# A change to a kernel

A Trainium2 kernel in raw Bass. Each change is traced through the code before it is run; then its result is given, and at the end why.

## The inputs

From the reference program:

~~~python
D_MODEL = 1024
BATCH = 1
SEQ = 256
DEPTH = 2
GRID_W = 64
CTX_LEN = 256
HEAD_DIM = 64
MIX_WIDTH = D_MODEL
A_HEADS = MIX_WIDTH // (2 * HEAD_DIM)
A_WIDTH = A_HEADS * HEAD_DIM
DECAY_LORA = 64
ICLR_LORA = 64
GATE_LORA = 128
B_HEADS = MIX_WIDTH // (2 * HEAD_DIM)
B_KV_HEADS = 2
WINDOW = 128
BLOCK = 128
C_HEADS = MIX_WIDTH // (2 * HEAD_DIM)
NA_KH = 8
NA_KW = 16
NA_QC = 16
NA_KC = 32
D_HEADS = MIX_WIDTH // (2 * HEAD_DIM)
D_KV_HEADS = 2
D_FF = 4 * D_MODEL
ROPE_BASE = 10000.0
NORM_EPS = 1e-6
GN_EPS = 64e-5
NEG_INF = -1e30
ATTN_SCALE = HEAD_DIM ** -0.5
N_EVEN = (DEPTH + 1) // 2
N_ODD = DEPTH // 2
A_IN = 3 * A_WIDTH + 2 * DECAY_LORA + 2 * ICLR_LORA + GATE_LORA
B_IN = (B_HEADS + 2 * B_KV_HEADS) * HEAD_DIM
C_IN = 3 * C_HEADS * HEAD_DIM
D_IN = (D_HEADS + 2 * D_KV_HEADS) * HEAD_DIM
EVEN_IN = A_IN + B_IN
ODD_IN = C_IN + D_IN
DEPTH_2 = 1
NSA_HEADS = 8
NSA_KV_GROUPS = 2
NSA_GROUP = NSA_HEADS // NSA_KV_GROUPS
NSA_HEAD_DIM = 64
ROPE_THETA = 500000.0
def setup_inputs(seed=0):
    out = dict(first_inputs(seed))
    for name, value in second_inputs(seed + 1).items():
        if name != "x":
            out[name + "_2"] = value
    return out
def setup_inputs(seed=0):
    import zlib
    import numpy as np
    out = dict(_drawn_inputs(seed))
    spreads = {}
    factors = {'a_w2': 8.0,
     'a_a0': 4.377,
     'a_gn_w': 3.195,
     'a_gn_b': 6.48,
     'b_sink': 8.0,
     'd_q_gain': 8.0,
     'd_k_gain': 8.0,
     'norm_mix_w_2': 4.207,
     'cmp_pe_k_2': 64.0,
     'cmp_pe_v_2': 64.0,
     'ret_gn_w_2': 8.0,
     'norm_ffn_w_2': 13.117,
     'ffn_conv_b_2': 26.881,
     'norm_final_w_2': 7.788,
     'c_rpb': 3.006}
    for name, (base, spread) in spreads.items():
        noise = np.random.default_rng([zlib.crc32(name.encode()), seed]).standard_normal(out[name].shape)
        drawn = base * np.exp(spread * noise) if base else spread * noise
        out[name] = jnp.asarray(drawn.astype(out[name].dtype))
    for name, factor in factors.items():
        out[name] = (out[name] * factor).astype(out[name].dtype)
    return out
~~~

## The kernel

This version passes the check below. Parts that the changes do not touch are left out, as marked.

~~~python
def program(nc, I, C, out):
    import math
    import concourse.bass as bass
    from concourse import mybir
    from contextlib import ExitStack
    F32, F32R = mybir.dt.float32, mybir.dt.float32r
    ALU = mybir.AluOpType
    ACT = mybir.ActivationFunctionType
    AX = mybir.AxisListType
    MUL, ADD, SUB, MAX = ALU.mult, ALU.add, ALU.subtract, ALU.max
    ctx = ExitStack()
    AREA = 53200
    WIN = []
    with ExitStack() as under:
        for i in range(AREA // 2048):
            WIN.append(under.enter_context(nc.sbuf_tensor(f"window{i}", [128, 2048], F32R)))
        under.enter_context(nc.sbuf_tensor("beyond", [128, AREA - len(WIN) * 2048], F32R))
        over_extra = under.enter_context(nc.sbuf_tensor("window_extra", [128, 2048], F32R))
    arena = ctx.enter_context(nc.sbuf_tensor("arena", [128, AREA], F32))
    extra = ctx.enter_context(nc.sbuf_tensor("extra", [128, 3584], F32))
# ... lines 21 to 28 left out
        def tick(self, *points, by=1):
            self.n += by
            for p in points:
                p.of, p.value = self, self.n
            return self.h, by
# ... lines 34 to 38 left out
        def then_inc(self, sem, by):
            return self
        def matmul(self, *a, **k):
            return self
        def wait_ge(self, sem, value):
            return self
# ... lines 45 to 52 left out
        def tick(self, *points):
            return self.done.tick(*points)
        def last(self):
            return self.done.now()
        def mark(self, point):
            point.of, point.value = self.done, self.done.n
        def wait_ge(self, *points):
            if isinstance(self.e, Stub):
                return
            far = {}
            for p in points:
                if p is not None and p.value > max(self.seen.get(p.of, 0), far.get(p.of, 0)):
                    far[p.of] = p.value
                assert p is None or p.of is not None
            for c, v in far.items():
                self.e.wait_ge(c.h, v)
                self.seen[c] = v
    pe, ve, sc, gp, sp = Line("tensor_done"), Line("vector_done"), Line("scalar_done"), Line("pool_done"), Line("sync_done")
    ENG = [pe, ve, sc, gp]
    table = {}
    def at(*key):
        return table.setdefault(key, Point())
# ... lines 75 to 79 left out
    def stage(name):
        return [at("stage", name, q) for q in ENG]
# ... lines 82 to 101 left out
    def rr(a, dt=None):
        of_extra = a.tensor.name == extra_name
        size = 3584 if of_extra else AREA
        c = a.offset % size
        span = sum((n - 1) * step for step, n in list(a.ap)[1:])
        assert c // 2048 == (c + span) // 2048 < (1 if of_extra else len(WIN)), (c, span)
        w = (over_extra if of_extra else WIN[c // 2048])[:, :]
        if dt is not None:
            w = w.bitcast(dt)
        ap = [list(x) for x in a.ap]
        ap[0][0] = w.ap[0][0]
        return bass.AP(tensor=w.tensor, offset=(a.offset // size) * 2048 + c % 2048, ap=ap)
# ... lines 114 to 117 left out
    XT, XH = sb(8, 512), sb(8, 512)
    X = Pair(XH, XT)
# ... lines 120 to 128 left out
    GB = sb(2, 1024)
    VC = sb(512)
    MOD = [sb(48, 2), sb(48, 2)]
    DER = sb(8, 8, 2)
    SSQ = sb(4, 2)
    RS = sb(4, 4)
# ... lines 135 to 142 left out
    plan = []
    def step(*a):
        plan.append(a)
# ... lines 146 to 150 left out
    def take(*key):
        assert idle, "no bank"
        b, before = idle.pop(0)
        assert key not in uses, key
        uses[key] = Use(b, before)
    def give(*key):
        u = uses[key]
        idle.append((u.b, u.empty))
    def bank(*key):
        return uses[key]
# ... lines 161 to 167 left out
    early = []
    chunks = {}
# ... lines 170 to 189 left out
    def chunk(key, parts, n, nk, whole=False):
        w = chunks[key] = Chunk(key, parts, n, nk, whole)
        v = w.ap[:, 0:n].rearrange("p (k f) -> p k f", k=nk)
        step("load", key)
        if whole:
# ... lines 195 to 209 stand in the diff
    def cols_of(key, W, pieces, nk=8):
        tot = sum(n for _, n in pieces)
        def parts(r):
# ... lines 213 to 219 left out
    def run(*gens):
        gens, over = list(gens), object()
# ... lines 222 to 228 left out
    def staggered_(gens):
        going, gens = [], list(gens)
# ... lines 231 to 258 left out
    def rows(ap):
# ... lines 260 to 318 left out
    norms = {}
    class Norm:
        def __init__(self, gain, shift, of, points, made=()):
            self.gain, self.shift, self.of, self.points, self.made = gain, shift, of, points, made
    def normed(T, k, before=None):
        if before:
            step("residual", T, k)
        yield
        step("square", T, k)
        yield
        step("scale rows", T, k)
        yield
        for q in (0, 4):
            take("x", T, k, q)
            step("x", T, k, q)
            give("x", T, k, q)
        yield
        for q in (0, 4):
            step("x hi", T, k, q)
        yield
        for q in (0, 4):
            step("x lo", T, k, q)
        yield
    def rows_of(k, q):
        return H[:, k, q * 128:q * 128 + 512].rearrange("p (a b) -> p a b", a=4)
# ... lines 344 to 350 stand in the diff
            step("spread", key, half)
            give("spread", key, half)
# ... lines 353 to 359 left out
    outs = {}
    class Out:
        def __init__(self, parts, x, ntok, O, points, ready, add, gate, then):
            self.parts, self.x, self.ntok, self.O, self.points, self.ready = parts, x, ntok, O, points, ready
            self.add, self.gate, self.then = add, gate, then
# ... lines 365 to 371 stand in the diff
                step("root table")
            for m in range(ntok):
                take("out", name, c, m)
            for y, (W, k0, x0, nk) in enumerate(parts):
                cols(("out", name, c, y), W, c * 512, 512, k0, nk)
                if c == 0 or y < len(parts) - 2:
                    step("out", name, c, y, tuple(range(ntok)))
# ... lines 379 to 407 stand in the diff
                next(g, None)
    at_x = lambda i: (lambda f, s: DER[:, i, f, s:s + 1], lambda f, s: MOD[i][:, f, s:s + 1])
    ff_x = lambda i, d: (lambda f, s: DER[:, d, f, s:s + 1], lambda f, s: MOD[i][:, 24 + f, s:s + 1])
# ... lines 411 to 423 left out
    for n, _ in enumerate(modulation(0, 0, 8)):
# ... lines 425 to 438 left out
    xr = x_ready("m0", range(4))
# ... lines 440 to 498 left out
    def attend(S, ready=lambda i: True):
# ... lines 500 to 578 left out
    NCH = 4
# ... lines 580 to 597 left out
    for _ in range(LANES):
# ... lines 599 to 602 left out
        z.X, z.B = [spare_or_new(NCH, 64) for _ in range(2)]
        lanes.append(z)
    wide = [extra[:, i * 1024:i * 1024 + 1024] for i in range(3)]
# ... lines 606 to 625 left out
    def unit(p, d, half):
# ... lines 627 to 671 left out
        for _ in range(4 * n):
# ... lines 673 to 796 left out
    out_proj("mix0", [(I["w_out"][0], k, k, 4) for k in (4, 0)], OP, 4, O_e, (), {k: [at("part o", k)] for k in range(8)}, gate=True,
             then=[normed("f0", k, True) for k in range(4)])
    xr = x_ready("f0", range(4))
    step("end", "mix0")
# ... lines 801 to 807 stand in the diff
        F.n, F.nt, F.xr, F.start = n, nt, xr, points
        F.h1 = Pair(sb_aligned(nt, n), sb_aligned(nt, n))
        F.O = sb(ntok, 1024)
        step("gate", i, 5)
        for part in range(32 // nt):
            if part:
                step("end", ("ff1 read", i))
# ... lines 815 to 827 stand in the diff
                    step("ff1 half", i, 1, (0, 1, 2, 3))
                if not first:
                    take("ff1", i, part, j)
                step("ff1", i, part, j)
                give("ff1", i, part, j)
                later.append(j)
                if len(later) > 2:
                    step("ff1 part", i, part, later.pop(0))
                if part == 0 and j == 3:
                    run(gate_rows_(i, 5, ntok // 2, []))
            for j in later:
                step("ff1 part", i, part, j)
            step("end", ("ff1", i, part))
            parts = fours(I["w_ff2"][i], part * nt, nt)
            end = part == 32 // nt - 1
# ... lines 843 to 858 stand in the diff
    OT_o = sb_aligned(8, 256)
    m_c = top[0]
    Rx_o, cosx_o, sinx_o, cmask, flipm = sb(128), sb(256), sb(256), sb(256), sb(128)
    bias = sb(2, 8, 256)
    rp = I["c_rpb"]
    bias_pairs = []
    for qt in range(2):
        for rq in range(2):
            for h in range(8):
                src = bass.AP(tensor=rp.tensor, offset=rp.offset + (h * 15 + 7 - (2 * qt + rq)) * 31 + 15 - 63,
                              ap=[[1, 64], [31, 4], [1, 64]])
# ... lines 870 to 906 stand in the diff
            take("qC", j)
# ... lines 908 to 975 left out
    norms["f1"] = Norm(*ff_x(1, 3), "mix1", [*stage("odd parts")], [at("gain", 3)])
    out_proj("mix1", fours(I["w_out"][1], 0, 8), OP_o, 2, O_o, (), {k: [at("part o odd", k // 2 * 2)] for k in range(8)}, gate=True,
             then=[normed("f1", k, True) for k in range(2)])
# ... lines 979 to 985 stand in the diff
    W_2 = I["w_in_2"][0]
    oN, oNh = sb_aligned(4, 256), sb(4, 256)
    ga = sb(2, 2048)
    qr, kr, vr, gr = sb(4, 256), sb(4, 256), sb(2, 1024), sb(2, 1024)
# ... lines 990 to 992 left out
    caus, identn = sb_within(128), sb_within(128)
# ... lines 994 to 1000 stand in the diff
            cols((nm, j, y), W_2, c0 + j * 512, 512, y * 4, 4)
# ... lines 1002 to 1011 stand in the diff
        take("qN", j)
# ... lines 1013 to 1016 left out
    for nm in ("kcv", "ksw"):
# ... lines 1018 to 1052 left out
        for nm in ("kc", "vc"):
# ... lines 1054 to 1089 left out
        for nm, c0 in (("qr", 1304), ("kr", 1816)):
# ... lines 1091 to 1098 left out
        for nm, c0, n in (("vr", 2328, 2), ("gr", 3352, 2), ("ga", 4376, 4)):
# ... lines 1100 to 1163 left out
    for n, _ in enumerate(branch("ret", I["w_ret_branch_2"][0], 8)):
# ... lines 1165 to 1186 left out
    later = []
# ... lines 1188 to 1213 left out
    def keys(e, q, p, d):
# ... lines 1215 to 1222 left out
    def scaled(e, q, p, d):
# ... lines 1224 to 1229 left out
        e.tensor_tensor(ka, ka, sg, MUL).then_inc(*q.tick(at("scaled", p, d)))
    def rotated(e, q, p, d):
        ar = AR[p % 2][d]
        q.wait_ge(q.last(), at("exps", p, d))
# ... lines 1234 to 1236 left out
    def gate_points(name, m):
        i, part = {"mix0": (0, 2), "mix1": (1, 2)}.get(name) or (name[1], 5)
        return [at("spread", ("gate", i, part, m // 2), h) for h in range(2)]
    def tensor(e):
# ... lines 1241 to 1245 left out
        def fm(w, f0, x, s, u, *points, last=False):
            pe.wait_ge(w.ready, u.before, *points)
            for k in range(w.nk):
                i = split_product(u.b[:, s], [a[:, k, f0:f0 + 128] for a in (w.v.hi, w.v.lo)], [a[:, k, s] for a in (x.hi, x.lo)],
                                  k == 0, k == w.nk - 1)
            i.then_inc(*pe.tick(u.full, *([w.used] if last else [])))
        def tm(w, x, m, u, *points, last=False):
            pe.wait_ge(w.ready, u.before, *points)
            for k in range(w.nk):
                i = split_product(u.b[:, 0:256], [a[:, k, m * 128:m * 128 + 128] for a in (x.hi, x.lo)],
                                  [a[:, k, 0:256] for a in (w.v.hi, w.v.lo)], k == 0, k == w.nk - 1)
            i.then_inc(*pe.tick(u.full, *([w.used] if last else [])))
        def fm_half(ws, x, us, h, fs, points):
# ... lines 1259 to 1265 stand in the diff
                if h:
                    i.then_inc(*pe.tick(us[f].full, *([w.used] if f % 2 else [])))
        N256, N512 = slice(0, 256), slice(0, 512)
# ... lines 1269 to 1292 left out
        def norm_x(T, k, q):
# ... lines 1294 to 1298 left out
        def spread(key, half):
# ... lines 1300 to 1305 left out
        def wide(w, x, x0, m, u, first, stop, *points, last=False):
            pe.wait_ge(w.ready, u.before, *points)
            for k in range(w.nk):
                i = split_product(u.b[:, :], [a[:, x0 + k, m * 128:m * 128 + 128] for a in (x.hi, x.lo)],
                                  [a[:, k, :] for a in (w.v.hi, w.v.lo)], first and k == 0, stop and k == w.nk - 1)
            if stop:
                i.then_inc(*pe.tick(u.full, *([w.used] if last else [])))
            elif last:
                i.then_inc(*pe.tick(w.used))
# ... lines 1315 to 1366 left out
        def scores(S, i):
            a, it = sets[S], sets[S].items[i]
            us = [bank("scores", S, i, h) for h in range(2)]
# ... lines 1370 to 1406 left out
        def of_unit(p, d, half):
            c0 = half * NCH
# ... lines 1409 to 1412 left out
        def unit_grams(*u):
# ... lines 1414 to 1422 left out
        def unit_lt(*u):
# ... lines 1424 to 1506 left out
        def ff1(i, part, j):
            F = ffs[i]
            if not (F.n == 512 and part == 0 and j < 4):
# ... lines 1510 to 1518 stand in the diff
            else:
                turned_back(bank("vD", 1), 4, PT0, at("vD rows"))
        def qC_(j):
            fm(chunks["qC", j // 2], (j % 2) * 128, X, N256, bank("qC", j), last=j % 2)
# ... lines 1523 to 1529 stand in the diff
            e.matmul(u.b[:, 0:n], bones, SQ[x % 3][:, 0:n], start=True, stop=True).then_inc(*pe.tick(u.full))
        def qN_(j):
            fm(chunks["qN", j // 2], (j % 2) * 128, X, N256, bank("qN", j), last=j % 2)
# ... lines 1533 to 1564 left out
                                     start=k == 0, stop=k == 1)
            t.then_inc(*pe.tick(u.full))
# ... lines 1567 to 1573 stand in the diff
            e.matmul(u.b[:, 0:256], kr[:, h, 0:128], qr[:, h, :], start=True, stop=True)
            e.matmul(u.b[:, 256:384], kr[:, h, 128:256], qr[:, h, 128:256], start=True, stop=True).then_inc(*pe.tick(u.full))
# ... lines 1576 to 1607 left out
        steps = {"vc 0": lambda: vc(0), "vc 1": lambda: vc(1), "mod": mod, "turn": turn, "x": norm_x, "spread": spread, "out": out,
# ... lines 1609 to 1621 left out
    def vector(e):
# ... lines 1623 to 1634 left out
        def turn(i, g):
            u, n = bank("turn", i, g), slice(8 * g, 8 * g + 8)
            b_ada = col("b_ada" + str(i), 8 * g, 8).rearrange("p (r f) -> p f r", f=2).unsqueeze(3).to_broadcast([128, 2, 4, 2])
            ve.wait_ge(ve.last(), u.full)
            e.tensor_tensor(MOD[i][:, n, :].rearrange("p (r f) s -> p f r s", f=2), u.b[:, 0:16].rearrange("p (f r s) -> p f r s", f=2, r=4),
# ... lines 1640 to 1645 stand in the diff
        def gain(d):
            i, g, part = gain_of[d]
# ... lines 1648 to 1651 left out
        def gate(i, part):
# ... lines 1653 to 1657 left out
        def spread(key, half):
            u, dst = bank("spread", key, half), spreads[key][1]
            if half:
                ve.wait_ge(ve.last(), u.full)
                e.tensor_copy(dst[:, 512:1024], u.b[:, :]).then_inc(*ve.tick(u.empty, at("spread", key, 1)))
        def inverse(k, *rooted):
            ve.wait_ge(ve.last(), at(*rooted))
            e.reciprocal(RS[:, k, 2:3], RS[:, k, 1:2]).then_inc(*ve.tick(at("inv", *rooted)))
# ... lines 1666 to 1672 stand in the diff
                return
            ve.wait_ge(ve.last(), u.full, *p.points)
            for j in range(4):
# ... lines 1676 to 1678 left out
                if p.shift:
                    e.tensor_scalar(o, i, g, p.shift(j, s), MUL, ADD).then_inc(*ve.tick(*last))
# ... lines 1681 to 1689 stand in the diff
            ve.wait_ge(ve.last(), *p.points)
            e.scalar_tensor_tensor(out=H[:, k, :], in0=outs[p.of].O[:, k, :], scalar=RS[:, k, 2:3], in1=H[:, k, :], op0=MUL,
# ... lines 1692 to 1713 stand in the diff
            ve.wait_ge(ve.last())
            e.tensor_scalar(mu0, mu0, -1.0, 1.0, MUL, ADD).then_inc(*ve.tick(at("mu0")))
# ... lines 1716 to 1730 left out
        def round_masks():
            ve.wait_ge(ve.last(), at("even consts"))
            e.tensor_copy(rr(identb), ident).then_inc(*ve.tick())
            ve.wait_ge(ve.last())
            e.tensor_copy(rr(wmask), wmask).then_inc(*ve.tick(at("wmask")))
# ... lines 1736 to 1753 left out
            e.tensor_tensor(x, x, tmp, ADD).then_inc(*ve.tick(at("rotated", name)))
# ... lines 1755 to 1804 left out
        def unit_grams(p, d, half):
# ... lines 1806 to 1817 left out
        def unit_out(p, d, half):
            b, c0 = bank("out", p, d, half), half * NCH
# ... lines 1820 to 1927 left out
        def ff1(i, part, j):
# ... lines 1929 to 1941 left out
                e.tensor_copy(qD[:, j, :], u.b[:, 0:256]).then_inc(*ve.tick(u.empty, at("qD", j)))
# ... lines 1943 to 1946 left out
                e.tensor_copy(vD, u.b[:, :].rearrange("p (k f) -> p k f", k=4)).then_inc(*ve.tick(u.empty, at("vD")))
# ... lines 1948 to 1960 left out
                e.tensor_copy(vC[:, k, :], u.b[:, :]).then_inc(*ve.tick(u.empty, at("vC")))
# ... lines 1962 to 1973 left out
        def part_o_odd(k):
            lo, hi = [a[:, k:k + 2, :] for a in (OP_o.lo, OP_o.hi)]
# ... lines 1976 to 2063 left out
        def ret_turn(i, q):
            u = bank("ret turned", i, q)
            hi, lo = [a[:, q:q + 4, i * 128:i * 128 + 128] for a in (oT.hi, oT.lo)]
# ... lines 2067 to 2069 left out
        def z_turn_(c):
            u = bank("z turned", c)
            hi, lo = [a[:, 2 * c:2 * c + 2, :].rearrange("p a b -> p (a b)") for a in (zT.hi, zT.lo)]
            ve.wait_ge(ve.last(), at("z rounded", c))
            e.tensor_tensor(rr(lo), u.b[:, :], rr(hi, F32), SUB).then_inc(*ve.tick(u.empty, at("z lo", c)))
# ... lines 2075 to 2087 left out
        def gated(j):
            if j >= 22:
                lo, hi = [a[:, j - 22, :] for a in (aT.lo, aT.hi)]
                ve.wait_ge(ve.last(), at("gated hi", j))
                e.tensor_tensor(rr(lo), lo, rr(hi, F32), SUB).then_inc(*ve.tick(at("gated", j - 22)))
        def final(k):
# ... lines 2094 to 2096 left out
            ve.wait_ge(ve.last(), at("final root", k))
            e.reciprocal(r, b).then_inc(*ve.tick())
            ve.wait_ge(ve.last(), at("spread", ("final",), 0))
# ... lines 2100 to 2106 stand in the diff
                 "unit out": unit_out, "unit states": unit_states, "prep norm": prep_norm, "prep recip": prep_recip,
                 "prep decay": prep_decay, "prep exps": prep_exps, "prep scale": prep_scale, "prep last": prep_last,
                 "prep rk": prep_rk, "prep bonus": prep_bonus, "chain": chain_, "gn mean": gn_mean, "gn recip": gn_recip,
# ... lines 2110 to 2119 left out
    def scalar(e):
# ... lines 2121 to 2124 left out
        def load_h(n):
            c = landed_h
            sc.wait_ge(*(stage("recurrence") if n else ()))
            e.dma_start(H[:, 0:2, :], I["x"][0].rearrange("(t p) d -> p t d", p=128)).then_inc(*c.tick(by=16))
            e.dma_start(H[:, 2:4, :], I["ctx"][0].rearrange("(t p) d -> p t d", p=128)).then_inc(*c.tick(at("h", n), by=16))
# ... lines 2130 to 2132 left out
        def load(count, point, parts):
# ... lines 2134 to 2144 left out
        def split(key):
            w = chunks[key]
            sc.wait_ge(sc.last(), w.landed, *w.high_free)
            copy(rr(w.high), w.ap[:, 0:w.n]).then_inc(*sc.tick(w.rounded))
        def spread(key, half):
            u, dst = bank("spread", key, half), spreads[key][1]
            if not half:
                sc.wait_ge(sc.last(), u.full, *spreads[key][2])
                copy(dst[:, 0:512], u.b[:, :]).then_inc(*sc.tick(u.empty, at("spread", key, 0)))
        def square(T, k):
            p = norms[T]
            sc.wait_ge(sc.last(), *([at("residual", T, k)] if p.of else []), *p.points)
# ... lines 2157 to 2165 stand in the diff
            e.activation(RS[:, k, 1:2], SSQ[:, k, 1:2], ACT.Sqrt, scale=1.0 / 1024, bias=RS[:, k, 3:4]).then_inc(*sc.tick(at("res root", T, k)))
        def root_table():
            sc.wait_ge(sc.last(), at("eps"))
            e.activation(spare_root, eps, ACT.Sqrt).then_inc(*sc.tick())
        def norm_x(T, k, q):
# ... lines 2171 to 2174 left out
            for j in range(4, 8):
                sc.wait_ge(sc.last())
                e.activation(X.lo[:, j, k * 128:k * 128 + 128], u.b[:, (j - 4) * 128:(j - 4) * 128 + 128], ACT.Identity,
                             scale=p.gain(j, s), bias=p.shift(j, s) if p.shift else 0.0).then_inc(
                    *sc.tick(*([u.empty, at("x raw", T, k, 4)] if j == 7 else [])))
        def x_hi(T, k, q):
            lo, hi = [a[:, q:q + 4, k * 128:k * 128 + 128] for a in (X.lo, X.hi)]
            sc.wait_ge(sc.last(), at("x raw", T, k, q))
            copy(rr(hi), lo).then_inc(*sc.tick(at("x hi", T, k, q)))
        def out_block(name, c, m):
            p, u, s = outs[name], bank("out", name, c, m), slice(c * 512, c * 512 + 512)
            if p.gate:
                sc.wait_ge(sc.last(), at("out sum", name, c, m) if p.add else u.full)
                e.activation(JUNK[:, s], p.O[:, m, s] if p.add else u.b[:, :], ACT.Square, accum_out=SSQ[:, m, c:c + 1]).then_inc(
                    *sc.tick(at("out square", name, c, m), at("out squares", name, m)))
            elif not p.add and (c + m) % 2 == 0:
                sc.wait_ge(sc.last(), u.full, *p.points)
                copy(p.O[:, m, s], u.b[:, :]).then_inc(*sc.tick(u.empty, at("out copied", name, c, m)))
# ... lines 2193 to 2236 left out
        def unit_grams(*u):
# ... lines 2238 to 2245 left out
        def unit_lt(*u):
# ... lines 2247 to 2298 left out
        def ff1(i, part, j):
# ... lines 2300 to 2337 left out
        def part_o_odd(k):
            lo, hi = [a[:, k:k + 2, :] for a in (OP_o.lo, OP_o.hi)]
# ... lines 2340 to 2393 left out
        def ret_turn(i, q):
            u = bank("ret turned", i, q)
            hi = oT.hi[:, q:q + 4, i * 128:i * 128 + 128]
            sc.wait_ge(sc.last(), u.full)
            copy(rr(hi), u.b[:, :].rearrange("p (a c) -> p a c", a=4)).then_inc(*sc.tick(at("ret rounded", i, q)))
        def z_turn_(c):
            u = bank("z turned", c)
            sc.wait_ge(sc.last(), u.full)
            copy(rr(zT.hi[:, 2 * c:2 * c + 2, :].rearrange("p a b -> p (a b)")), u.b[:, :]).then_inc(*sc.tick(at("z rounded", c)))
        def up(j):
# ... lines 2404 to 2406 left out
            e.activation(a, u.b[:, 0:256], ACT.Identity, scale=col("ffn_conv_w_2", 88 + j), bias=col("ffn_conv_b_2", j)).then_inc(
                *sc.tick(at("conv 2", j)))
        def gated(j):
            if j < 22:
                sc.wait_ge(sc.last(), at("conv", j))
                e.activation(aT.lo[:, j, :], U[j % 4], ACT.Silu).then_inc(*sc.tick(at("silu u", j)))
            else:
                sc.wait_ge(sc.last(), at("gate u", j))
                copy(rr(aT.hi[:, j - 22, :]), aT.lo[:, j - 22, :]).then_inc(*sc.tick(at("gated hi", j)))
        def final(k):
            a = tiny[:, 4 * k:4 * k + 1]
            sc.wait_ge(sc.last(), at("final h", k))
            e.activation(junkf, H[:, k, :], ACT.Square, accum_out=a).then_inc(*sc.tick(at("final squared", k)))
# ... lines 2420 to 2426 stand in the diff
                 "prep squares": prep_squares, "prep norm": prep_norm, "prep v": prep_v, "prep lora": prep_lora,
                 "prep decay": prep_decay, "prep exps": prep_exps, "gn squares": gn_squares, "gn var": gn_var,
# ... lines 2429 to 2431 left out
                 "ret square": ret_square, "ret norm": lambda: (sc.wait_ge(sc.last()),
                                                               e.activation(a1, a1, ACT.Sqrt, scale=1.0 / 256, bias=eps).then_inc(*sc.tick(at("ret root")))),
# ... lines 2434 to 2438 left out
    def gpsimd(e):
        gp.begin(e)
        def unit_grams(*u):
            z, before = lane_of[u]
            (p, d, half), free = u, [at("unit free", *before)] if before else stage("even")
            gp.wait_ge(gp.last(), at("recurrence consts"), *free)
            for l in (1, 2):
                gp.wait_ge(gp.last(), at("l", *u))
                level(z, d, l).then_inc(*gp.tick(at("level", *u, l)))
            gp.wait_ge(gp.last(), at("r", *u))
            e.tensor_tensor(z.G[:, :, 1], z.G[:, :, 1], tri[:, d:d + 1, 1, :].to_broadcast([128, NCH, 64]), MUL).then_inc(
                *gp.tick(at("r masked", *u)))
            gp.wait_ge(gp.last(), at("k", *u))
            e.tensor_tensor(z.K, z.K, tri[:, d:d + 1].to_broadcast([128, NCH, 2, 64]), MUL).then_inc(*gp.tick(at("k masked", *u)))
        def level(z, d, l):
            return e.tensor_tensor(z.L[l % 2], z.G[:, :, 0], lvl[:, 1 - d, l:l + 1, :].to_broadcast([128, NCH, 64]), MUL)
        def unit_lt(p, d, half, l):
# ... lines 2456 to 2461 stand in the diff
            gp.wait_ge(gp.last())
            e.tensor_tensor(rr(OT_e[:, k, :]), OT_e[:, k, :], rr(OP.hi[:, k, :], F32), SUB).then_inc(*gp.tick(at("part o", k)))
        def ff1(i, part, j):
            F, a = ffs[i], ffs[i].h1.lo[:, j, :]
            if F.n == 256 and j % 2:
                gp.wait_ge(gp.last(), at("relu", i, part, j))
                e.tensor_tensor(a, a, a, MUL).then_inc(*gp.tick(at("relu2", i, part, j)))
        def mask_bias():
            for qt in range(2):
                gp.wait_ge(gp.last(), at("odd consts"), at("bias"))
                e.tensor_tensor(bias[:, qt, :, :], bias[:, qt, :, :], cmask.unsqueeze(1).to_broadcast([128, 8, 256]), ADD).then_inc(
                    *gp.tick(at("bias masked")))
        def ret_gates():
            for i in range(2):
                gp.wait_ge(gp.last(), at("gr"), at("spread", ("ret",), 0), at("spread", ("ret",), 1))
                e.tensor_tensor(gr[:, i, :], gr[:, i, :], gwr, MUL).then_inc(*gp.tick(at("gw gated", i)))
        def up(j):
            if j >= 22:
                a = aT.lo[:, j - 22, :]
# ... lines 2481 to 2487 stand in the diff
            if name in steps:
                steps[name](*a)
    landed_first, landed_columns, landed_h, landed_even, landed_units, landed_odd, landed_bias, landed_ret, landed_second, landed_decay, stored = [
        landing(x) for x in ("first", "columns", "h", "even", "units", "odd", "bias", "ret", "second", "decay", "stores")]
    def sync(e):
        sp.begin(e)
        def load(count, point, parts):
# ... lines 2495 to 2516 left out
        steps = {"first columns": first_columns, "load": ring, "recurrence start": recurrence_start, "load bias": load_bias,
# ... lines 2518 to 2525 left out
    block = ctx.enter_context(nc.Block())
# ... lines 2527 to 2532 left out
def tables():
# ... lines 2534 to 2537 left out
    T = {"ident": np.eye(128), "bones": np.kron(np.eye(2), np.ones((64, 64)))}
# ... lines 2539 to 2547 left out
    inv = f(10000.0) ** (-np.arange(16, dtype=f) / f(16))
# ... lines 2549 to 2554 left out
    inv = np.power(f(500000.0), -np.arange(8, dtype=f) / f(8))
# ... lines 2556 to 2562 left out
    inv = np.power(f(10000.0), -np.arange(64, dtype=f) / f(64))
# ... lines 2564 to 2604 left out
def kernel(**inputs):
# ... lines 2606 to 2610 left out
    arrays, I, C = {}, {}, {}
    for name in _INS:
        a = np.ascontiguousarray(inputs[name])
        arrays["in_" + name] = a
        I[name] = nc.dram_tensor("in_" + name, a.shape, mybir.dt.float32, kind="ExternalInput").ap()
    for name, a in tables().items():
        arrays["t_" + name] = a
        C[name] = nc.dram_tensor("t_" + name, a.shape, mybir.dt.float32, kind="ExternalInput").ap()
# ... lines 2619 to 2622 left out
~~~

## The check

Each version is built for the chip and then run in the instruction-level simulator with its race detector on. The run must end, and the outputs must be finite and agree with the reference within bounds. A version can fail by a data race, a semaphore race, a deadlock, NaN or inf, wrong values, a read of memory that it has not written, or a refusal by the build. The simulator fills memory that was never written with NaN and refuses most reads of bytes that still belong to an earlier tile. The race detector takes semaphore waits and drains, with what follows from them, as order. Queue order serves between TensorE's matmuls and transposes, except in the row-tile case below; on another engine it does not order a compute instruction's write after an earlier compute instruction's read, whatever the distance. It also counts as data races, when nothing orders them, two engines on one PSUM bank and 32-partition quadrant, reads included; two matmuls from different row tiles of one tiling mode into one bank and quadrant; and two Pool instructions in which different Q7 cores both read or both write the same 16 partitions, the cores being counted from each operand's start partition. A wait on an engine's compute instruction covers its earlier compute instructions. Most reads of SBUF or PSUM bytes last written under another tensor's name are refused, padding included.

## Change 1, to the kernel above

~~~diff
--- before.py
+++ after.py
@@ -195,15 +195,17 @@
             w.v, w.ready = v, w.landed
         else:
             w.v = Pair(w.high.rearrange("p (k f) -> p k f", k=nk), v)
+            w.pool = False
             if not early:
                 step("split", key)
             else:
-                plan.insert(early.pop(0), ("split", key))
-                early[:] = [n + 1 for n in early]
+                n, w.pool = early.pop(0)
+                plan.insert(n, ("split", key))
+                early[:] = [(n + 1, q) for n, q in early]
         if not early or whole and len(early) == 1:
             here()
     def here():
-        early[:] = [len(plan)]
+        early[:] = [(len(plan), False)]
     def cols(key, W, c0, n, k0=0, nk=8, whole=False):
         src = W[k0 * 128:(k0 + nk) * 128, c0:c0 + n].rearrange("(k p) f -> p k f", p=128)
         chunk(key, lambda r: [(r[:, 0:nk * n].rearrange("p (k f) -> p k f", k=nk), src)], nk * n, nk, whole)
@@ -344,7 +346,7 @@
     def scaled_rows(k, q):
         return XH[:, q:q + 4, k * 128:k * 128 + 128]
     def x_ready(T, ks):
-        return [at("x lo", T, k, 4) for k in ks]
+        return [at("x lo", T, k, q) for k in ks for q in (0, 4)]
     def spread_(key):
         for half in range(2):
             take("spread", key, half)
@@ -365,7 +367,7 @@
     trailing = []
     def fours(W, k0, nk, x0=0):
         return [(W, k0 + k, x0 + k, min(4, nk - k)) for k in range(0, nk, 4)]
-    def out_proj(name, parts, x, ntok, O, points=(), ready=None, add=False, gate=False, then=(), ahead=None):
+    def out_proj(name, parts, x, ntok, O, points=(), ready=None, add=False, gate=False, then=()):
         outs[name] = Out(parts, x, ntok, O, points, ready, add, gate, then)
         for c in range(2):
             if c and (then or not gate):
@@ -379,29 +381,37 @@
                 elif y == len(parts) - 1:
                     for m in range(ntok):
                         step("out", name, c, y - 1, (m,))
-                        if then and m > 1:
-                            next(then[m - 2])
+                        last, before = [then[i:i + 1] if i >= 0 else () for i in (m - 1, m - 2)]
+                        on_by(before, 1)
+                        on_by(last, 1)
+                        on_by(before, 2)
                         step("out", name, c, y, (m,))
-                        if then and m > 1:
-                            next(then[m - 2])
-                            next(then[m - 2])
-                        if ahead and m == ntok - 1:
-                            ahead()
                         step("out block", name, c, m)
+                        on_by(last, 1)
+                        if gate:
+                            step("out gate", name, c, m)
                         give("out", name, c, m)
-                        if then:
-                            last = then[m - 1] if m == ntok - 1 else iter(())
-                            next(last, None)
-                            for _ in range(3):
-                                next(then[m])
-                                next(last, None)
-                            if m == ntok // 2 - 1:
-                                early.append(len(plan))
+                        on_by(then[m:m + 1], 1)
+                        if then and not m:
+                            early.append((len(plan), True))
             if c == 0:
                 for m in range(ntok):
                     step("out block", name, c, m)
+                    if gate:
+                        step("out gate", name, c, m)
                     give("out", name, c, m)
-        trailing[:] = then[-1:]
+        trailing[:] = [ends(*then[-2:])] if then else []
+    def on_by(gens, n):
+        for g in gens:
+            for _ in range(n):
+                next(g)
+    def ends(a, b):
+        on_by([a, b, a, a, b], 1)
+        yield
+        on_by([b], 1)
+        yield
+        on_by([b], 2)
+        yield
     def trail(n=3):
         for _ in range(n):
             for g in trailing:
@@ -801,7 +811,7 @@
     top[0] = m_layer
     gains(1, "g_pre_mix", 1, 2)
     ffs = {}
-    def ffn(i, ntok, xr, T, norm_gain, norm_shift, points, ahead=None):
+    def ffn(i, ntok, xr, T, norm_gain, norm_shift, points):
         n = ntok * 128
         nt = 8192 // n
         F = ffs[i] = Buffers()
@@ -815,13 +825,17 @@
             later = []
             for j in range(nt):
                 first = n == 512 and part == 0 and j < 4
+                if j == 0 and n == 256:
+                    trail()
                 if j % 2 == 0 and not (first and j):
                     for y in (0, 1) if first else (j // 2,):
                         cols(("ff1", i, part, y), I["w_ff1"][i], (part * nt + 2 * y) * 128, 256)
                 if first and j == 0:
                     for f in range(4):
                         take("ff1", i, 0, f)
-                    step("ff1 half", i, 0, (0, 1, 2))
+                    step("ff1 half", i, 0, (0,))
+                    trail(1)
+                    step("ff1 half", i, 0, (1, 2))
                     trail(1)
                     step("ff1 half", i, 0, (3,))
                     trail()
@@ -843,16 +857,9 @@
             if end:
                 norms[T] = Norm(norm_gain, norm_shift, ("ff2", i, part), [*stage(("ff1", i, part))])
             out_proj(("ff2", i, part), parts, F.h1, ntok, F.O, (), {j: [at("ff1 part", i, part, j)] for j in range(nt)},
-                     part > 0, end, then=[normed(T, k, True) for k in range(ntok)] if end else (), ahead=ahead if end else None)
+                     part > 0, end, then=[normed(T, k, True) for k in range(ntok)] if end else ())
         return x_ready(T, range(ntok))
-    W_o, odd_x = I["w_in_odd"][0], x_ready("m1", range(4))
-    def local_values():
-        for k in range(4):
-            take("vC", k)
-        for y in range(2):
-            cols(("vC", y), W_o, 1024, 512, y * 4, 4)
-        step("vC", 0, 0)
-    ffn(0, 4, xr, "m1", lambda f, s: DER[:, 2, f, s:s + 1], lambda f, s: MOD[1][:, f, s:s + 1], [*stage("mix0")], local_values)
+    xr = ffn(0, 4, xr, "m1", lambda f, s: DER[:, 2, f, s:s + 1], lambda f, s: MOD[1][:, f, s:s + 1], [*stage("mix0")])
     norms["m1"].made = [at("gain", 2)]
     step("end", "ff0")
     top[0] = m_layer
@@ -870,37 +877,41 @@
                 bias_pairs.append((bias[rq * 64:rq * 64 + 64, qt, h, :].rearrange("p (a b) -> p a b", a=4), src))
     qC, kC, vC = sb(4, 256), sb(4, 512), sb(4, 512)
     qD, kD, vD = sb(4, 256), sb(2, 512), sb(4, 128)
-    for k in range(4):
-        if k:
-            step("vC", 0, k)
-        if k == 1:
-            trail()
-        step("vC", 1, k)
-        give("vC", k)
-    bias_loads = iter(range(0, len(bias_pairs), 4))
+    W_o = I["w_in_odd"][0]
+    odd_x = xr
     for j in range(4):
         if j % 2 == 0:
             cols(("qD", j // 2), W_o, 1536 + j * 128, 256)
         take("qD", j)
         step("qD", j)
         give("qD", j)
-        step("load bias", next(bias_loads))
+        trail((1, 0, 1, 1)[j])
     cols(("kD",), W_o, 2048, 128)
     take("kD")
     step("kD")
     give("kD")
-    step("load bias", next(bias_loads))
     cols(("vD",), W_o, 2176, 128)
-    for part in range(2):
-        take("vD", part)
-        step("vD", part)
-        give("vD", part)
-        step("load bias", next(bias_loads))
+    take("vD", 0)
+    step("vD", 0)
+    give("vD", 0)
+    take("vD", 1)
+    step("vD", 1)
+    give("vD", 1)
     step("odd start")
     back()
     c_done = []
+    bias_loads = iter(range(0, len(bias_pairs), 4))
     def c_proj():
-        step("load bias", next(bias_loads))
+        for k in range(4):
+            take("vC", k)
+        for y in range(2):
+            cols(("vC", y), W_o, 1024, 512, y * 4, 4)
+            for k in range(4):
+                step("vC", y, k)
+                if y:
+                    give("vC", k)
+                step("load bias", next(bias_loads))
+                yield
         for j in range(4):
             if j % 2 == 0:
                 cols(("qC", j // 2), W_o, j * 128, 256)
@@ -979,7 +990,6 @@
     xr = x_ready("f1", range(2))
     step("end", "mix1")
     top[0] = m_layer
-    trail()
     xr = ffn(1, 2, xr, "m2", lambda f, s: col("norm_mix_w_2", f), None, [*stage("mix1")])
     step("end", "ff1")
     top[0] = m_layer
@@ -994,7 +1004,7 @@
     w2k, w2v = sb(2, 128), sb(2, 64)
     qN, KCV, KSW = sb(4, 256), sb(2, 2, 256), sb(2, 2, 256)
     second_x = xr
-    def values_gates(nm, j, c0, between=lambda: None):
+    def values_gates(nm, j, c0, between):
         for k in range(2):
             take(nm, j, k)
         for y in range(2):
@@ -1002,10 +1012,12 @@
         for k in range(2):
             for y in range(2):
                 step("vg", nm, j, y, k)
-                if not k and not y:
+                if not k:
                     between()
             give(nm, j, k)
-    values_gates("vr", 0, 2328, trail)
+    trail(1)
+    values_gates("vr", 0, 2328, lambda: trail(1))
+    trail()
     for j in range(4):
         if j % 2 == 0:
             cols(("qN", j // 2), W_2, j * 128, 256)
@@ -1259,7 +1271,7 @@
             s = slice(256 * h, 256 * h + 256)
             for f in fs:
                 w, f0 = ws[f // 2], f % 2 * 128
-                pe.wait_ge(w.ready, us[f].before, *points[2 * h:2 * h + 2])
+                pe.wait_ge(w.ready, us[f].before, *points[4 * h:4 * h + 4])
                 for k in range(8):
                     i = split_product(us[f].b[:, s], [a[:, k, f0:f0 + 128] for a in (w.v.hi, w.v.lo)],
                                       [a[:, k, s] for a in (x.hi, x.lo)], k == 0, k == 7)
@@ -1510,9 +1522,9 @@
                 fm(chunks["ff1", i, part, j // 2], (j % 2) * 128, X, slice(0, F.n), bank("ff1", i, part, j),
                    *(F.xr if part == 0 else ()), last=j % 2)
         def qD_(j):
-            fm(chunks["qD", j // 2], (j % 2) * 128, X, N256, bank("qD", j), last=j % 2)
+            fm(chunks["qD", j // 2], (j % 2) * 128, X, N256, bank("qD", j), *odd_x[:4], last=j % 2)
         def kD_():
-            fm(chunks["kD",], 0, X, N512, bank("kD"), last=True)
+            fm(chunks["kD",], 0, X, N512, bank("kD"), *odd_x, last=True)
         def vD_(part):
             if part == 0:
                 fm(chunks["vD",], 0, X, N512, bank("vD", 0), last=True)
@@ -1523,7 +1535,7 @@
         def kC_(j):
             fm(chunks["kC", j // 2], (j % 2) * 128, X, N512, bank("kC", j), last=j % 2)
         def vC_(y, k):
-            wide(chunks["vC", y], X, 4 * y, k, bank("vC", k), y == 0, y == 1, odd_x[k], last=k == 3)
+            wide(chunks["vC", y], X, 4 * y, k, bank("vC", k), y == 0, y == 1, last=k == 3)
         def d_sums(x):
             u, n = bank("d sums", x), d_parts[x][2]
             pe.wait_ge(u.before, at("d squares", x))
@@ -1567,7 +1579,7 @@
         def qkr(nm, j):
             fm(chunks[nm, j // 2], (j % 2) * 128, X, N256, bank(nm, j), last=j % 2)
         def vg(nm, j, y, k):
-            wide(chunks[nm, j, y], X, 4 * y, k, bank(nm, j, k), y == 0, y == 1, second_x[k], last=k == 1)
+            wide(chunks[nm, j, y], X, 4 * y, k, bank(nm, j, k), y == 0, y == 1, *second_x[2 * k:2 * k + 2], last=k == 1)
         def ret_s(h):
             u = bank("ret s", h)
             pe.wait_ge(u.before, *stage("second attention"))
@@ -1640,6 +1652,8 @@
                             b_ada, ADD).then_inc(*ve.tick(u.empty))
         def split(key):
             w = chunks[key]
+            if w.pool:
+                return
             raw = w.ap[:, 0:w.n]
             ve.wait_ge(ve.last(), w.rounded)
             e.tensor_tensor(rr(raw), raw, rr(w.high, F32), SUB).then_inc(*ve.tick(w.ready))
@@ -1666,7 +1680,8 @@
         def scale_rows(T, k):
             inverse(k, "root", T, k)
             ve.wait_ge(ve.last(), *norms[T].points)
-            e.tensor_scalar(scaled_rows(k, 0), rows_of(k, 0), RS[:, k, 2:3], None, MUL).then_inc(*ve.tick(at("scaled rows", T, k, 0)))
+            for q in (0, 4):
+                e.tensor_scalar(scaled_rows(k, q), rows_of(k, q), RS[:, k, 2:3], None, MUL).then_inc(*ve.tick(at("scaled rows", T, k, q)))
         def norm_x(T, k, q):
             p, u, s = norms[T], bank("x", T, k, q), 0 if k < 2 else 1
             if q:
@@ -1681,9 +1696,10 @@
                 else:
                     e.tensor_scalar(o, i, g, None, MUL).then_inc(*ve.tick(*last))
         def x_lo(T, k, q):
-            lo, hi = [a[:, q:q + 4, k * 128:k * 128 + 128] for a in (X.lo, X.hi)]
-            ve.wait_ge(ve.last(), at("x hi", T, k, q))
-            e.tensor_tensor(rr(lo), lo, rr(hi, F32), SUB).then_inc(*ve.tick(at("x lo", T, k, q)))
+            if not q:
+                lo, hi = [a[:, 0:4, k * 128:k * 128 + 128] for a in (X.lo, X.hi)]
+                ve.wait_ge(ve.last(), at("x hi", T, k, 0))
+                e.tensor_tensor(rr(lo), lo, rr(hi, F32), SUB).then_inc(*ve.tick(at("x lo", T, k, 0)))
         def residual(T, k):
             p = norms[T]
             inverse(k, "res root", T, k)
@@ -1692,22 +1708,21 @@
                                    op1=ADD).then_inc(*ve.tick(at("residual", T, k)))
         def out_block(name, c, m):
             p, u, s = outs[name], bank("out", name, c, m), slice(c * 512, c * 512 + 512)
-            o, i, r = p.O[:, m, s], u.b[:, :], GB[:, m // 2, s]
+            o, i = p.O[:, m, s], u.b[:, :]
             if p.gate and c:
                 ve.wait_ge(ve.last(), at("out square", name, 0, m))
                 e.tensor_scalar(RS[:, m, 3:4], SSQ[:, m, 0:1], 1.0 / 1024, 1e-6, MUL, ADD).then_inc(*ve.tick(at("first squares", name, m)))
             if p.add:
                 ve.wait_ge(ve.last(), u.full)
                 e.tensor_tensor(o, o, i, ADD).then_inc(*ve.tick(u.empty, at("out sum", name, c, m)))
-                if p.gate:
-                    ve.wait_ge(ve.last(), at("out square", name, c, m), *gate_points(name, m))
-                    e.tensor_tensor(o, o, r, MUL).then_inc(*ve.tick())
-            elif p.gate:
-                ve.wait_ge(ve.last(), at("out square", name, c, m), *gate_points(name, m))
-                e.tensor_tensor(o, i, r, MUL).then_inc(*ve.tick(u.empty))
-            elif (c + m) % 2:
+            elif not p.gate and (c + m) % 2:
                 ve.wait_ge(ve.last(), u.full)
                 e.tensor_copy(o, i).then_inc(*ve.tick(u.empty, at("out copied", name, c, m)))
+        def out_gate(name, c, m):
+            p, u, s = outs[name], bank("out", name, c, m), slice(c * 512, c * 512 + 512)
+            o, r = p.O[:, m, s], GB[:, m // 2, s]
+            ve.wait_ge(ve.last(), at("out square", name, c, m), *gate_points(name, m))
+            e.tensor_tensor(o, o if p.add else u.b[:, :], r, MUL).then_inc(*ve.tick(*([] if p.add else [u.empty])))
         def even_start():
             ve.wait_ge(ve.last())
             e.tensor_tensor(mu0, col("a_mu_prev", 0, 15), col("a_mu_next", 0, 15), ADD).then_inc(*ve.tick())
@@ -2100,7 +2115,7 @@
             e.scalar_tensor_tensor(out=fin[:, k, :], in0=H[:, k, :], scalar=r, in1=gwf, op0=MUL, op1=MUL).then_inc(
                 *ve.tick(at("final", k)))
         steps = {"vc 0": lambda: vc(0), "vc 1": lambda: vc(1), "turn": turn, "split": split, "gain": gain, "gate": gate,
-                 "spread": spread, "scale rows": scale_rows, "x": norm_x, "x lo": x_lo, "residual": residual, "out block": out_block,
+                 "spread": spread, "scale rows": scale_rows, "x": norm_x, "x lo": x_lo, "residual": residual, "out block": out_block, "out gate": out_gate,
                  "even start": even_start, "qB": qB_, "vB": vB_, "sink": sink, "pA": pA_, "rotate": rotate_, "swap": swap_,
                  "round masks": round_masks, "round caus": round_caus, "scores": scores, "scale p": scale_p, "values": values, "recurrence start": recurrence_start,
                  "unit grams": unit_grams, "unit tlt": unit_tlt,
@@ -2157,9 +2172,6 @@
             e.activation(JUNK, H[:, k, :], ACT.Square, accum_out=RS[:, k, 0:1]).then_inc(*sc.tick(at("squared", T, k)))
             sc.wait_ge(sc.last(), at("eps"))
             e.activation(RS[:, k, 1:2], RS[:, k, 0:1], ACT.Sqrt, scale=1.0 / 1024, bias=eps).then_inc(*sc.tick(at("root", T, k)))
-        def scale_rows(T, k):
-            sc.wait_ge(sc.last(), at("inv", "root", T, k), *norms[T].points)
-            e.activation(scaled_rows(k, 4), rows_of(k, 4), ACT.Identity, scale=RS[:, k, 2:3]).then_inc(*sc.tick(at("scaled rows", T, k, 4)))
         def residual(T, k):
             p = norms[T]
             sc.wait_ge(sc.last(), at("out squares", p.of, k), at("first squares", p.of, k))
@@ -2420,7 +2432,7 @@
             sc.wait_ge(sc.last())
             e.activation(tiny[:, 4 * k + 1:4 * k + 2], a, ACT.Sqrt, scale=1.0 / 1024, bias=eps).then_inc(*sc.tick(at("final root", k)))
         steps = {"load h": load_h, "more columns": more_columns, "silu": silu, "rows": rows_, "split": split, "spread": spread,
-                 "square": square, "root table": root_table, "scale rows": scale_rows, "x": norm_x, "x hi": x_hi,
+                 "square": square, "root table": root_table, "x": norm_x, "x hi": x_hi,
                  "residual": residual, "out block": out_block,
                  "even start": even_start, "kB": kB_, "vB": vB_, "pA": pA_, "pA gates": pA_gates, "scores": scores, "turn p": turn_p,
                  "unit grams": unit_grams, "unit lt": unit_lt, "unit turned": unit_turned, "unit lv": unit_lv, "unit solve": unit_solve,
@@ -2456,6 +2468,17 @@
             if l < 4:
                 gp.wait_ge(gp.last(), at("level read", p, d, half, l))
                 level(lane_of[p, d, half][0], d, l + 2).then_inc(*gp.tick(at("level", p, d, half, l + 2)))
+        def x_lo(T, k, q):
+            if q:
+                lo, hi = [a[:, 4:8, k * 128:k * 128 + 128] for a in (X.lo, X.hi)]
+                gp.wait_ge(gp.last(), at("x hi", T, k, 4))
+                e.tensor_tensor(rr(lo), lo, rr(hi, F32), SUB).then_inc(*gp.tick(at("x lo", T, k, 4)))
+        def split(key):
+            w = chunks[key]
+            if w.pool:
+                raw = w.ap[:, 0:w.n]
+                gp.wait_ge(gp.last(), w.rounded)
+                e.tensor_tensor(rr(raw), raw, rr(w.high, F32), SUB).then_inc(*gp.tick(w.ready))
         def part_o(k):
             gp.wait_ge(gp.last(), *stage("units"), *([at("gn out", k)] if k < 4 else []))
             e.tensor_copy(rr(OP.hi[:, k, :]), OT_e[:, k, :]).then_inc(*gp.tick())
@@ -2481,7 +2504,7 @@
                 gp.wait_ge(gp.last(), at("conv", j), at("silu u", j - 22))
                 e.tensor_tensor(a, a, U[j % 4], MUL).then_inc(*gp.tick(at("gate u", j)))
         later = lambda f: lambda p, d: f(e, gp, p, d) if p else None
-        steps = {"unit grams": unit_grams, "unit lt": unit_lt, "prep exps": later(keys), "prep scale": later(scaled), "prep last": later(rotated),
+        steps = {"x lo": x_lo, "split": split, "unit grams": unit_grams, "unit lt": unit_lt, "prep exps": later(keys), "prep scale": later(scaled), "prep last": later(rotated),
                  "part o": part_o, "ff1": ff1, "mask bias": mask_bias, "ret gates": ret_gates, "up": up,
                  "end": lambda name: gp.mark(at("stage", name, gp))}
         for name, *a in plan:
~~~

### Trace

1. Hunks in order.
 - `chunk`: `early` entries become `(position, pool)`; `w.pool` selects the engine of the second half of `split`.
 - `x_ready`: two points per k, (k,0) and (k,4).
 - `out_proj`: new interleave, new step "out gate", `ends`, early entry at m = 0.
 - `ffn`: `ahead` removed, `trail` moved.
 - Odd layer: `vC` and the bias loads move into `c_proj`.
 - `values_gates`: `between` called twice.
 - Tensor waits: `points[4*h:4*h+4]`, `odd_x`, `second_x`.
 - Vector: `split` skips pool chunks, `scale_rows` does both halves, `x_lo` only q = 0, `out_gate` split off.
 - Scalar: `scale_rows` removed.
 - Pool: `x_lo` for q = 4, and `split`.

2. Does every `normed` generator run to its end? It has six stops: residual, square, scale rows, x, x hi, x lo.
 - ntok 4, m = 0: residual 0. m = 1: square 0, block, scale 0, gate, residual 1. m = 2: x 0, square 1, hi and lo 0, block 2, scale 1, gate 2, residual 2. m = 3: the same one further on, ending with residual 3.
 - Then a = k2 stands after scale, b = k3 after residual. `on_by([a, b, a, a, b], 1)` gives x2, square3, hi2, lo2, scale3; then x3; then hi3 and lo3. Six each.
 - ntok 2: a = k0 after scale, b = k1 after residual, as needed by `ends`. No `next` overruns, and `trail` uses `next(g, None)`.

3. Is gated O ready for the residual? "out gate" for m stands before `on_by(then[m:m + 1], 1)` on Vector, and `residual` starts with `inverse`, which waits `ve.last()`. For c = 0 the gate step also precedes the give. Without `add`, the gate reads the bank after "out square" and ticks `u.empty`; with `add`, "out sum" ticks `u.empty`. One tick each, so the bank is released after its last reader.

4. Can Vector and Scalar wait on each other at m = 1? Scalar runs square 0 (needs residual 0), then its out block 1 (needs "out sum" when `add`). Vector runs residual 0, first squares and out sum 1, scale 0 (needs root 0), gate 1 (needs out square 1). At m = 2 Vector does x0, lo 0 (needs Scalar's hi 0), block 2. Scalar does x0, square 1, hi 0, block 2. Each wait points to an earlier plan place, or one way within the same step, so no cycle appears.

5. `scale_rows` on Vector. `inverse` ticks, then `ve.wait_ge(ve.last(), *norms[T].points)` precedes both writes, rows XH[0:4] and XH[4:8]. They are disjoint, so the pair needs no wait between. The removed Scalar function waited "inv" and the points; its reader of `RS[:, k, 2:3]` is gone, which removes a hazard. Old readers of XH[4:8] now include Pool's `x_lo`. The points printed for m1, f1 and m2 are `stage(...)`, which lists all of `ENG`, Pool included.

6. Pool `x_lo`, q = 4. Scalar writes raw X.lo[4:8], then hi, ticking "x hi" 4. Pool waits that point, so it sees both. Its operands are SBUF, all starting at partition 0, so each Q7 core stays on its own 16 partitions; the Trainium skill's GPSIMD page warns of cores reading partitions another core wrote, which does not arise, and `gp.last()` is waited too. `rr(lo)` starts 2048 columns into a 4096-column buffer, the same window as x hi's Scalar slice. The names match the old Vector form.

7. Do the consumers wait for both halves now?
 - `fm_half`: h = 0 takes entries 0 to 3, so k 0 and 1; h = 1 takes 4 to 7.
 - `qD_`: `odd_x[:4]` is tokens 0 to 255. `kD_`: all eight.
 - `vC_` drops its wait, but Tensor runs it after `kD_`, whose wait covers it.
 - `vg`: `second_x[2 * k:2 * k + 2]` from a list of four.
 - ff1 for n 256: `*F.xr`.
 The users of the m0 list lie in left-out lines; nothing can be concluded there.

8. Do the trails put x lo before those waits in plan order? qD trail counts (1,0,1,1): k2 whole plus k3 scale, then x3, then hi3 and lo3, all before kD. ff1: after half 0 f0, f1–2 and f3, before half 1. ffn 1: `trail()` at j = 0 before "ff1". vr: `trail(1)`, then after (y0,k0) and (y1,k0), before k1. The remaining `trail()` finds nothing. All close. Trailing steps after "end ff0" read H, RS, X and PSUM, not F.O, because residual 3 is already done.

9. Pool `split`. Scalar's copy ticks `w.rounded`, Pool waits it, subtracts in place, ticks `w.ready`; Vector returns early, so one engine owns the tick. Tensor waits `w.ready` and later releases the chunk by `w.used`, so the next load comes after Pool's work.

10. Could the early place at m = 0 (was m = 1 for ntok 4) deadlock? Scalar would stand there until the second following chunk lands. The last two chunks of `out_proj` are released only at m = 3, so a ring that reused one of them for that chunk would stick at m = 0. The chunk before them is finished before the m loop. If the ring reuses neither of the last two for it, the move adds no dependency that could close a cycle. Positions: the first insert shifts the second entry by one, as `(n + 1, q)` says.

11. Bias loads: 2·2·8 = 32 pairs in fours give 8. Before: 4 + 1 + 2 + 1. Now 2·4 = 8 in `c_proj`. The count matches and the iterator does not run out.

12. Banks: `vC` holds four during eight yields, next to whatever `run` interleaves. "no bank" is asserted at build, and the interleaved generators are left out. In `out_proj` c = 1 with ntok 4 takes four, of which two are given before the first x bank is taken; ffn 0 holds four beside the x banks, and each x bank is given at once. No shortage is visible.

13. `values_gates` loses its default; the only printed call passes one.

14. Forecast: no fault follows from the printed lines. The riskiest new access is Pool's in-place subtraction on X.lo[4:8], closed by `gp.wait_ge(gp.last(), at("x hi", T, k, 4))` and by the doubled `x_ready`. The remaining risk lies in unseen users of the m0 list and in bank supply beside `c_proj`. The version should pass.

Verdict before the run: it passes the check (chance of passing: 77 in 100).

### Result

The version passed the check. It also gave the right result on a Trainium2 chip.

## Why change 1 passed

A near version read memory that it had not written, or went out of bounds:

~~~text
RuntimeError: Attempt to read data for sbuf tensor window2 (id: 8) accessed memory that's potentially conflicting with
  - arena (line 19, 
~~~

From that version to this one:

~~~diff
--- before.py
+++ after.py
@@ -1272,5 +1272,5 @@
             for f in fs:
                 w, f0 = ws[f // 2], f % 2 * 128
-                pe.wait_ge(w.ready, us[f].before, *points[2 * h:2 * h + 2])
+                pe.wait_ge(w.ready, us[f].before, *points[4 * h:4 * h + 4])
                 for k in range(8):
                     i = split_product(us[f].b[:, s], [a[:, k, f0:f0 + 128] for a in (w.v.hi, w.v.lo)],
~~~

The easiest place to break was the wait in `fm_half`. `x_ready` now yields two points per token block, `for k in ks for q in (0, 4)`, because Vector's `x_lo` rounds rows 0 to 3 and Pool's rows 4 to 7. A half of 256 tokens is two blocks, hence four points, and `points[4 * h:4 * h + 4]` takes them: k 0 and 1 for h = 0, k 2 and 3 for h = 1.

The near version kept `points[2 * h:2 * h + 2]`. On an eight-point list that gives k 0 for the first half and k 1 for the second, so the matmuls for k 1, then for k 2 and 3, had no named wait on their operands. Its run stopped with a read of `window2` whose bytes were still the `arena`'s. Those bytes are written through `arena` views (the scaled rows in `XH`) until the rounding writes them through `rr`. The message as shown does not name the pair; likely it is the second half, whose last trailing steps stand just before it in the plan.

The rule comes from the check and the message: most reads of bytes last written under another tensor's name are refused. The one-line difference pins the cause.

The trace in hindsight. The forecast was right. Step 7 decided it: "h = 0 takes entries 0 to 3, so k 0 and 1; h = 1 takes 4 to 7", which is exactly the line the near version lacked. Step 8 added that the trailing steps stand before the reads in the plan. Two side remarks were false, without effect on the verdict. Step 6 put `rr(lo)` in "the same window as x hi's Scalar slice", but `X.lo` and `X.hi` are separate 4096-column buffers, `XT` and `XH`, so those slices lie in different 2048-column windows. Step 12 said that `vC` "holds four during eight yields", but at y = 1 `give("vC", k)` stands before each yield, so four banks are held over the first four yields only. The recounts agree: six stops per generator, 32 pairs in fours giving 8 loads both before and after, and a list of four for `second_x`.

Step 7 left the users of the m0 list open, step 10 reasoned about a chunk ring that is left out, and step 12 guessed at bank supply beside `c_proj`. The pass settles these three for this build; the chip also gave the right result.

To carry over. When a change splits one completion point per block into several on different engines, recount every slice and index taken from that list of points at each reader, since a slice that is too short still builds and simply waits for too little.
